# A change to a kernel

A Trainium2 kernel in raw Bass for eight cores. Each change is traced through the code before it is run; then its result is given, and at the end why.

## The inputs

From the reference program:

~~~python
D_MODEL = 1024
BATCH = 4
SEQ = 4096
DEPTH = 1
CHUNK = 64
SSM_INNER = 1024
SSM_HEAD_DIM = 64
SSM_HEADS = SSM_INNER // SSM_HEAD_DIM
SSM_GROUPS = 2
SSM_STATE = 128
SSM_CONV = 4
SSM_CONV_DIM = SSM_INNER + 2 * SSM_GROUPS * SSM_STATE
LRU_WIDTH = 1024
LRU_BLOCKS = 16
LRU_BLOCK = LRU_WIDTH // LRU_BLOCKS
LRU_CONV = 4
LRU_C = 8.0
FFN_DIM = 3072
FFN_CONV = 3
N_BRANCHES = 2
RMS_EPS = 1e-6
IN_SPLITS = (
    SSM_INNER,
    SSM_INNER + SSM_CONV_DIM,
    SSM_INNER + SSM_CONV_DIM + SSM_HEADS,
    SSM_INNER + SSM_CONV_DIM + SSM_HEADS + LRU_WIDTH,
    SSM_INNER + SSM_CONV_DIM + SSM_HEADS + 2 * LRU_WIDTH,
)
N_IN = SSM_INNER + SSM_CONV_DIM + SSM_HEADS + 2 * LRU_WIDTH + N_BRANCHES * D_MODEL
def setup_inputs(seed: int = 0) -> dict:
    key = jax.random.key(seed)
    ks = jax.random.split(key, 32)
    L = DEPTH
    f32 = jnp.float32
    def nrm(k, shape, scale):
        return jax.random.normal(k, shape, f32) * scale
    def gain(k, shape):
        return 1.0 + 0.05 * jax.random.normal(k, shape, f32)
    dt0 = jnp.exp(jax.random.uniform(ks[8], (L, SSM_HEADS), f32, np.log(1e-3), np.log(1e-1)))
    a_c = jax.random.uniform(ks[16], (L, LRU_WIDTH), f32, 0.9, 0.999)
    a0 = a_c ** (1.0 / LRU_C)
    return {
        "x": nrm(ks[0], (BATCH, SEQ, D_MODEL), 1.0),
        "mix_pre_norm": gain(ks[1], (L, D_MODEL)),
        "mix_post_norm": gain(ks[2], (L, D_MODEL)),
        "w_in": nrm(ks[3], (L, D_MODEL, N_IN), D_MODEL ** -0.5),
        "ssm_conv_w": nrm(ks[4], (L, SSM_CONV, SSM_CONV_DIM), SSM_CONV ** -0.5),
        "ssm_conv_b": nrm(ks[5], (L, SSM_CONV_DIM), 0.02),
        "ssm_dt_bias": dt0 + jnp.log(-jnp.expm1(-dt0)),
        "ssm_a_log": jnp.log(jax.random.uniform(ks[6], (L, SSM_HEADS), f32, 1.0, 16.0)),
        "ssm_d": 1.0 + 0.1 * jax.random.normal(ks[7], (L, SSM_HEADS), f32),
        "ssm_norm": gain(ks[9], (L, SSM_INNER)),
        "w_proj_ssm": nrm(ks[10], (L, SSM_INNER, D_MODEL), SSM_INNER ** -0.5),
        "lru_conv_w": nrm(ks[11], (L, LRU_CONV, LRU_WIDTH), LRU_CONV ** -0.5),
        "lru_conv_b": nrm(ks[12], (L, LRU_WIDTH), 0.02),
        "lru_wr": nrm(ks[13], (L, LRU_BLOCKS, LRU_BLOCK, LRU_BLOCK), LRU_BLOCK ** -0.5),
        "lru_br": nrm(ks[14], (L, LRU_BLOCKS, LRU_BLOCK), 0.02),
        "lru_wi": nrm(ks[15], (L, LRU_BLOCKS, LRU_BLOCK, LRU_BLOCK), LRU_BLOCK ** -0.5),
        "lru_bi": nrm(ks[17], (L, LRU_BLOCKS, LRU_BLOCK), 0.02),
        "lru_lambda": jnp.log(a0) - jnp.log1p(-a0),
        "w_proj_lru": nrm(ks[18], (L, LRU_WIDTH, D_MODEL), LRU_WIDTH ** -0.5),
        "gate_b": nrm(ks[19], (L, N_BRANCHES, D_MODEL), 0.02),
        "w_out": nrm(ks[20], (L, D_MODEL, D_MODEL), D_MODEL ** -0.5),
        "ffn_pre_norm": gain(ks[21], (L, D_MODEL)),
        "ffn_post_norm": gain(ks[22], (L, D_MODEL)),
        "w_ffn_up": nrm(ks[23], (L, D_MODEL, 2 * FFN_DIM), D_MODEL ** -0.5),
        "ffn_conv_w": nrm(ks[24], (L, FFN_CONV, 2 * FFN_DIM), FFN_CONV ** -0.5),
        "ffn_conv_b": nrm(ks[25], (L, 2 * FFN_DIM), 0.02),
        "w_ffn_down": nrm(ks[26], (L, FFN_DIM, D_MODEL), FFN_DIM ** -0.5),
    }
~~~

## The kernel

This version passes the check below. Parts that the changes do not touch are left out, as marked.

~~~python
import contextlib
import numpy as np
import ml_dtypes
import concourse.bass as bass
import concourse.mybir as mybir
from concourse.bass_utils import run_bass_kernel_spmd
F32 = mybir.dt.float32
BF16 = mybir.dt.bfloat16
AF = mybir.ActivationFunctionType
ALU = mybir.AluOpType
D = 1024
NIN = 6672
FF = 3072
T = 512
NJ = T // 128
EPS = 1e-6
# ... lines 17 to 23 stand in the diff
XB_LAST = 6
# ... lines 25 to 44 left out
class Tally:
# ... lines 46 to 48 left out
        self.at = {}
        self.known = None
    def up(self, sem, *event, by=1):
        self.n[sem] = self.n.get(sem, 0) + by
        self.at[event] = (sem, self.n[sem])
        return self.sems.get(sem), by
    def same(self, event, as_event):
        self.at[event] = self.at[as_event]
    def on(self, *event):
        if self.known is None:
            return None, 0
        sem, value = self.known[event]
        return self.sems[sem], value
# ... lines 62 to 68 left out
        self.do = engine
        self.past = {}
    def wait_ge(self, sem, value):
        if sem is None or self.past.get(id(sem), 0) >= value:
            return
        self.past[id(sem)] = value
        self.do.wait_ge(sem, value)
SEMS = ["p_norm", "p_in", "p_ssd", "p_lru", "p_mix", "p_ffn",
# ... lines 77 to 82 left out
def build_program():
    nc = bass.Bass("TRN2", target_bir_lowering=False)
    NT = len(MODES)
    NF = MODES.count("F")
    F0 = MODES.index("F")
# ... lines 88 to 93 left out
    dram["w_up"] = nc.dram_tensor("w_up", [D, 2 * FF], F32, kind="ExternalInput").ap()
    dram["w_down"] = nc.dram_tensor("w_down", [FF, D], F32, kind="ExternalInput").ap()
# ... lines 96 to 102 stand in the diff
    wscr = nc.dram_tensor("wscr", [len(GROUPS), 128, 8 * 512], BF16).ap()
    es = contextlib.ExitStack()
    def sb(name, shape, dtype):
# ... lines 106 to 112 stand in the diff
    flag = sb("flag", [128, 1], F32)
    cst = sb("cst", [128, NCST], F32)
    U = tri[:, 0, :]
    G = tri[:, 1, :]
# ... lines 117 to 121 left out
    halo_l = sb("halo_l", [128, 8, 3], F32)
# ... lines 123 to 129 stand in the diff
    h_tok = [sb(f"h_tok{i}", [128, 1024], BF16) for i in range(2)]
# ... lines 131 to 135 left out
    xsT = [regA[:, 4096 + c * T:4096 + (c + 1) * T] for c in range(8)]
# ... lines 137 to 142 left out
    BT = [sb(f"BT{g}", [128, T], BF16) for g in range(2)]
    CT = [sb(f"CT{g}", [128, T], BF16) for g in range(2)]
    B_tok = [sb(f"B_tok{j}", [128, 256], BF16) for j in range(NJ)]
    y_aT = sb("y_aT", [128, 8, T], BF16)
# ... lines 147 to 157 stand in the diff
    xs_dec = sb("xs_dec", [128, 1024], BF16)
    ya_tok = sb("ya_tok", [128, 1024], BF16)
    xsD = sb("xsD", [128, 1024], BF16)
# ... lines 161 to 163 left out
    bank = [pair[i // 2][:, i % 2, :] for i in range(8)]
    bankb = [b.bitcast(BF16) for b in bank]
    resident = {g: slots[g[1]] if g[0] == "xb" else slots[3] if g[1] == 0 else y_aT for g in RESIDENT}
    tally = Tally()
    up, on = tally.up, tally.on
    where = {}
# ... lines 170 to 176 left out
    def hT_of(ti):
        return y_bT if ti in (0, 2) else hT
# ... lines 179 to 203 left out
    def full_chunks(ti):
        return [j for j in range(NJ) if full(ti, j)]
# ... lines 206 to 223 left out
    def pe_program(pe):
        frees = {}
        def take(b, at, *freed):
            for event in frees.get(b, ()):
                pe.wait_ge(*on(*event))
            frees[b] = freed
            where[at] = b
            return bank[b]
        def weights(ti, *g):
            k = len(plan)
            plan.append((ti, g))
            pe.wait_ge(*on("w_in", k))
            return k, slots[k % NSLOT]
# ... lines 237 to 244 left out
        def norm_T(n, ti, j, b):
# ... lines 246 to 252 stand in the diff
            pe.wait_ge(*on("nm_c", 1, ti, NJ - 1))
            pe.wait_ge(*on("wdt"))
            for j in range(NJ):
                for kc in range(8):
                    mm = pe.do.matmul(bank[b][:, j * 16:(j + 1) * 16], hT_of(ti)[:, kc, j * 128:(j + 1) * 128], wdt[:, kc, :],
                                      start=(kc == 0), stop=(kc == 7))
            mm.then_inc(*up("p_norm", "dt", ti))
# ... lines 260 to 266 stand in the diff
                    pe.do.matmul(bank[b][:, 64 + j * 16:80 + j * 16], G, adt[:, j, :], start=True, stop=not later)
                    for i in later:
                        pe.do.matmul(bank[b][:, 64 + j * 16:80 + j * 16], ONES, adt[:, i, :], start=False, stop=(i == later[-1]))
# ... lines 270 to 275 stand in the diff
                b = 2 * (i % 4) + u % 2
# ... lines 277 to 281 left out
            mm.then_inc(*up("p_in", "xb", ti, u0))
        def lx_pair(ti, p, w, pr):
            for ch in (2 * p, 2 * p + 1):
                b = 2 * pr + ch % 2
                take(b, ("lx", ti, ch), ("lx_free", ti, 2 * p))
# ... lines 287 to 293 stand in the diff
            pe.wait_ge(*on("xcb", ti, ch))
            pe.do.matmul(bank[2 * pr], bd[:, ch, :], xcb[ch % 2][:], start=True, stop=True)
            pe.do.matmul(bank[2 * pr + 1], bd[:, 8 + ch, :], xcb[ch % 2][:], start=True, stop=True).then_inc(*up("p_lru", "ri", ti, ch))
        def ly_pair(ti, p, w, pr):
            cs = last_cols(ti)
            for ch in (2 * p, 2 * p + 1):
# ... lines 300 to 323 stand in the diff
            b = 4 + ssd_k[0] % 4
# ... lines 325 to 327 left out
        def front(ti, j):
            js = slice(j * 128, (j + 1) * 128)
            b = ssd_bank(("cb", ti, j), ("cb_m", ti, j))
            for g in range(2):
                mm = pe.do.matmul(bank[b][:, g * 128:(g + 1) * 128], BT[g][:, js], CT[g][:, js], start=True, stop=True)
# ... lines 333 to 341 stand in the diff
            for g in range(2):
                b = ssd_bank(("st", ti, s, g), ("st_a", ti, s, g))
                for j in js:
                    pe.wait_ge(*on("xs_dec", ti, j))
                    rhs = xs_dec if full(ti, j) else xs_tok[j]
                    mm = pe.do.matmul(bank[b], B_tok[j][:, g * 128:(g + 1) * 128], rhs[:, g * 512:(g + 1) * 512],
                                      start=(j == js[0]), stop=(j == js[-1]))
                mm.then_inc(*up("p_ssd", "st", ti, s, g))
        def y_off(ti, j):
            js = slice(j * 128, (j + 1) * 128)
            pe.wait_ge(*on(*state_before(ti, j)))
            for g in range(2):
                b = ssd_bank(("yo", ti, j, g), ("yo_m", ti, j, g))
                pe.do.matmul(bank[b], CT[g][:, js], ssm_state_bf[:, g * 512:(g + 1) * 512],
                             start=True, stop=True).then_inc(*up("p_ssd", "yo", ti, j, g))
        def y_diag(ti, j):
            pe.wait_ge(*on("xdt", ti, j))
# ... lines 359 to 365 stand in the diff
                                      start=False, stop=(e8 == 7))
                mm.then_inc(*up("p_ssd", "yd", ti, j, g))
        def y_T(ti, j):
# ... lines 369 to 375 stand in the diff
            n = cs.stop - cs.start
            for k in range(2):
                take(2 * pr + k, ("mg", ti, m, k), ("mg_t", ti, m))
                mm = fm(bank[2 * pr + k][:, 0:n], w, 256 * k + (m % 2) * 128, hT_of(ti), cs)
            mm.then_inc(*up("p_mix", "mg", ti, m))
        def projections(ti, m, w, pr):
            cs = last_cols(ti)
            n = cs.stop - cs.start
            for k, y_T_ in ((0, y_aT), (1, y_bT)):
                take(2 * pr + k, ("mp", ti, m, k), ("mp_m", ti, m))
                mm = fm(bank[2 * pr + k][:, 0:n], w, 256 * k + (m % 2) * 128, y_T_, cs)
            mm.then_inc(*up("p_mix", "mp", ti, m))
        def w_out(ti):
            k0, w0 = weights(ti, "wo", 0)
# ... lines 390 to 399 left out
        def prefix_tile(ti, mode):
# ... lines 401 to 403 left out
            lx_pair(ti, 1, kept("lx", 0), 3)
# ... lines 405 to 412 stand in the diff
                        ly_pair(ti, p, w, p % 2)
# ... lines 414 to 423 left out
            if mode == "S":
# ... lines 425 to 429 left out
                norm_T(1, ti + 1, 3, 5)
# ... lines 431 to 436 stand in the diff
            y_off(ti, 3)
# ... lines 438 to 440 left out
            for m in range(9):
                if m < 8:
                    if m % 2 == 0:
                        gk, gw = weights(ti, "mg", m // 2)
# ... lines 445 to 447 left out
                if m > 0:
                    if m % 2 == 1:
                        pk, pw = weights(ti, "mp", m // 2)
# ... lines 451 to 458 left out
            for c in range(24):
                if c % 4 == 0:
                    gk, gw = weights(ti, "ug", c // 4)
# ... lines 462 to 474 left out
        def own_tile(ti):
            for h in (2, 0, 1):
                k, w = weights(ti, "xb", h)
                for i, (u0, u1) in enumerate(XB_PAIRS):
                    if u0 // 4 == h:
                        xb_pair(ti, i, w)
# ... lines 481 to 530 stand in the diff
                projections(ti, m, pw, 2 + m % 2)
                tally.same(("w_free", pk), ("mp", ti, m))
            w_out(ti)
            for j in range(NJ):
                norm_T(2, ti, j, 2 * j)
            pe.wait_ge(*on("nm_c", 2, ti, NJ - 1))
            for c in range(24):
                if c % 4 == 0:
                    gk, gw = weights(ti, "ug", c // 4)
# ... lines 540 to 573 left out
        for ti, mode in enumerate(MODES):
# ... lines 575 to 578 left out
    def act_program(act):
        def ACT(out, in_, func, **kw):
            return act.do.activation(out=out, in_=in_, func=func, **kw)
# ... lines 582 to 635 left out
        def xb_out(ti, i):
            u0, u1 = XB_PAIRS[i]
            if MODES[ti] == "S" and u0 == 10:
                tally.same(("xb_fn", ti, u1), ("xb_free", ti, u0))
                return
            for u in (u0, u1):
                act.wait_ge(*on("xb_tap", ti, u, 2))
                dst = xsT[u] if u < 8 else BT[u - 8][:] if u < 10 else CT[u - 10][:]
                ACT(dst, xb_acc(u), AF.Silu).then_inc(*up("a_in", "xb_fn", ti, u))
# ... lines 645 to 694 left out
        def ly_out(ti, p):
            cs = last_cols(ti)
            for ch in (2 * p, 2 * p + 1):
                act.wait_ge(*on("ly", ti, ch))
                ACT(y_bT[:, ch, cs], bank[where["ly", ti, ch]][:, 0:cs.stop - cs.start], AF.Gelu_apprx_tanh).then_inc(*up("a_in", "ly_g", ti, ch))
        def gates_out(ti, m):
# ... lines 701 to 714 left out
            mm.then_inc(*up("a_mix", "mg_t", ti, m))
# ... lines 716 to 725 stand in the diff
            if full(ti, js[-1]):
                act.wait_ge(*on("yo", ti, js[-1], 1))
            ACT(ssm_state_bf[:], ssm_state[:], AF.Copy).then_inc(*up("a_ssd", "st_b", ti, s))
# ... lines 729 to 738 left out
        def y_T_out(ti, j):
            act.wait_ge(*on("yT", ti, j))
            if MODES[ti] == "H":
                act.wait_ge(*on("cv", GID["lx", 1]))
            ACT(y_aT[:, :, j * 128:(j + 1) * 128], bankb[where["yT", ti, j]].rearrange("p (c t) -> p c t", t=128),
                AF.Copy).then_inc(*up("a_ssd", "yT_c", ti, j))
# ... lines 745 to 813 left out
        def own_tile(ti):
            i_f = ti - F0
            if i_f == 0:
                act.wait_ge(*on("flagged"))
                ACT(ssm_state_bf[:], ssm_state[:], AF.Copy).then_inc(*up("a_ssd", "st_flag"))
            for i in range(6):
                xb_in(ti, i)
                if i > 0:
                    xb_out(ti, i - 1)
            lx_in(ti, 0)
            xb_out(ti, 5)
            for j in range(NJ):
# ... lines 826 to 857 stand in the diff
                    wo_r(ti, j)
# ... lines 859 to 863 left out
            for c in range(25):
                if c < 24:
# ... lines 866 to 871 stand in the diff
                    for k in range(2):
# ... lines 873 to 880 stand in the diff
                    ACT(a, a, AF.Gelu_apprx_tanh).then_inc(*up("a_ffn", "ff_g", ti, c - 1))
            act.wait_ge(*on("edge_v", ti))
            ACT(edge_t[:, 0, :, 0, :], edge_t[:, 0, :, 0, :], AF.Gelu_apprx_tanh).then_inc(*up("a_ffn", "edge_g", ti))
# ... lines 884 to 893 left out
                    decays_out(ti + 1)
# ... lines 895 to 901 stand in the diff
        norm_r(1, 0, range(NJ))
        act.wait_ge(*on("const"))
        ACT(cst[:, C_A:C_A + 16], rowb[:, R_ALOG:R_ALOG + 16], AF.Exp).then_inc(*up("a_const", "alog"))
        ACT(cst[:, C_SP:C_SP + 8], cvec[:, O_LAM:O_LAM + 8], AF.Exp, scale=-1.0).then_inc(*up("a_const", "lam0"))
# ... lines 906 to 912 left out
        for ti, mode in enumerate(MODES):
# ... lines 914 to 917 left out
    def dve_program(dve):
        def TT(out, a, b, op):
            return dve.do.tensor_tensor(out=out, in0=a, in1=b, op=op)
# ... lines 921 to 929 left out
        def norm_out(ti, j):
            dve.wait_ge(*on("nm_t", 1, ti, j))
            dve.do.tensor_copy(out=hT[:, :, j * 128:(j + 1) * 128],
                               in_=bankb[where["nm", 1, ti, j]].rearrange("p (c t) -> p c t", t=128)).then_inc(*up("v_norm", "nm_c", 1, ti, j))
        def dt_bias(ti):
            dve.wait_ge(*on("dt", ti))
            TT(dtv[:, :, :], bank[where["dt", ti]][:, 0:64].rearrange("p (j e) -> p j e", e=16),
               rowb[:, R_DTB:R_DTB + 16].unsqueeze(1).broadcast_to([128, 4, 16]), ALU.add).then_inc(*up("v_norm", "dt_b", ti))
# ... lines 938 to 944 stand in the diff
        def conv(st, ti, u0, acc, hc, woff, sem):
            both = (u0, u0 + 1)
            dve.wait_ge(*on(st + "_in", ti, u0))
            for u in both:
                TT(acc(u)[:, 0:3], acc(u)[:, 0:3], hc[:, u, :], ALU.add).then_inc(*up(sem, st + "_pre", ti, u))
# ... lines 950 to 962 left out
        def lx_conv(ti, p):
            conv("lx", ti, 2 * p, xcf, hc_l, O_CWL, "v_lru")
# ... lines 965 to 987 left out
        def lru_ix(ti, p):
            for ch in (2 * p, 2 * p + 1):
                dve.wait_ge(*on("lx_t", ti, ch))
                dve.wait_ge(*on("xcb", ti, ch))
                STT(lru_i(ch), lru_i(ch), 1.0, xcf(ch), ALU.add, ALU.mult).then_inc(*up("v_lru", "lx_ix", ti, ch))
        def lru_b(ti, p):
            for ch in (2 * p, 2 * p + 1):
                dve.wait_ge(*on("lx_m", ti, ch))
                dve.wait_ge(*on("lx_ix", ti, ch))
                TT(lru_i(ch), lru_i(ch), lru_r(ch), ALU.mult).then_inc(*up("v_lru", "lx_b", ti, ch))
# ... lines 998 to 1006 left out
        def lru_y(ti, p):
            cs = last_cols(ti)
# ... lines 1009 to 1012 left out
        def mask(ti, j):
            dve.wait_ge(*on("cb", ti, j))
            TT(cbTm[j % 2][:, :, :], bank[where["cb", ti, j]][:, 0:256].rearrange("p (g l) -> p g l", l=128),
               U.unsqueeze(1).broadcast_to([128, 2, 128]), ALU.mult).then_inc(*up("v_ssd", "cb_m", ti, j))
        def mix_weights(ti, j):
            dve.wait_ge(*on("cb_m", ti, j))
            dve.wait_ge(*on(*MT_by[j % 2]))
# ... lines 1020 to 1034 stand in the diff
                dve.wait_ge(*on("yo_m", ti, j, g))
                TT(ybuf[:, gs], ybuf[:, gs], bank[where["yd", ti, j, g]], ALU.add).then_inc(*up("v_ssd", "yd_a", ti, j, g))
            dve.wait_ge(*on("yd_a", ti, j, 1))
            dve.wait_ge(*on("z_s", ti, j, 1))
# ... lines 1039 to 1069 left out
        def prefix_tile(ti, mode):
# ... lines 1071 to 1074 left out
                    dve.do.tensor_copy(out=bd[:, :, :], in_=bdf).then_inc(*up("v_const", "bd"))
# ... lines 1076 to 1100 left out
            if mode == "S":
# ... lines 1102 to 1110 left out
                decays(ti + 1)
# ... lines 1112 to 1122 stand in the diff
            y_norm(ti, 3)
# ... lines 1124 to 1138 left out
            decays(ti + 1)
# ... lines 1140 to 1165 stand in the diff
                merge(ti, m)
# ... lines 1167 to 1208 left out
            for j in DOWN_J:
                dve.wait_ge(*on("dn_w", ti, 1, j))
                for h, dw in ((0, dw0[j]), (1, dw1(j))):
                    xs = x_tok[j][:, h * 512:(h + 1) * 512]
                    STT(xs, dw, stat[:, R_DN + j:R_DN + j + 1], xs, ALU.mult, ALU.add).then_inc(*up("v_ffn", "out", ti, j))
        h_by = [("ready",), ("ready",)]
        state_by = [("ready",)]
# ... lines 1216 to 1227 stand in the diff
        dve.wait_ge(*on("cst"))
        dve.wait_ge(*on("ready"))
# ... lines 1230 to 1234 left out
        for ti, mode in enumerate(MODES):
# ... lines 1236 to 1239 left out
    def pool_program(pool):
# ... lines 1241 to 1249 left out
        def TT(out, a, b, op):
            return pool.do.tensor_tensor(out=out, in0=a, in1=b, op=op)
# ... lines 1252 to 1265 left out
        def before(ti):
# ... lines 1267 to 1270 left out
            else:
                s, l = ("xb_in", ti - 1, XB_LAST), ("lx_in", ti - 1, 6)
# ... lines 1273 to 1285 stand in the diff
            TT(heads(xsD[:, :]), heads(xs_tok[j]), per_head(rowb[:, R_D:R_D + 16], 16), ALU.mult).then_inc(*up("g_ssd", "xsD", ti, j))
            pool.wait_ge(*on(*mult_by[j % 2]))
            TT(heads(xdt[j % 2][:, :]), heads(xs_tok[j]), per_head(dtv[:, j, :], 16), ALU.mult).then_inc(*up("g_ssd", "xdt", ti, j))
            mult_by[j % 2] = ("yd", ti, j, 1)
            xsD_by[0] = ("yd", ti, j, 1)
        def lru_keep(ti, p):
            for ch in (2 * p, 2 * p + 1):
# ... lines 1293 to 1299 stand in the diff
            bias = cvec[:, O_CBF:O_CBF + 48].rearrange("p (g c k) -> p c g k", g=2, k=1).broadcast_to([128, 24, 2, 2])
            pool.wait_ge(*on("f_in", ti, 23))
# ... lines 1302 to 1313 left out
        pool.do.dma_start(out=wdt[:, :, :], in_=w_view[:, :, 2560:2576]).then_inc(*up("d_wdt", "wdt", by=16))
# ... lines 1315 to 1323 left out
        for t in (ssm_state, ssm_state_bf, lru_h):
# ... lines 1325 to 1337 stand in the diff
        for ti, mode in enumerate(MODES):
            if mode != "F":
                lru_keep(ti, 0)
                lru_keep(ti, 1)
                if mode == "S":
                    lru_keep(ti, 2)
                    lru_keep(ti, 3)
# ... lines 1345 to 1362 stand in the diff
                before(ti + 1)
            edges(ti)
    def sp_program(sp):
        def load_x(ti, j, dst, sem, event):
            sp.do.dma_start(out=dst, in_=dram["x"][ti * T + j * 128:ti * T + (j + 1) * 128, :]).then_inc(*up(f"{sem}{j}", event, ti, j, by=16))
        def store(ti):
            o = (ti - F0) * T
# ... lines 1370 to 1376 stand in the diff
        sp.do.dma_start(out=rowb[:], in_=d_rowb).then_inc(*up("d_const", "const", by=16))
        sp.do.dma_start(out=bdf, in_=d_bd).then_inc(*up("d_bd", "bd_in", by=16))
        for ti in range(F0 - 1):
# ... lines 1380 to 1390 left out
        for k, (ti, g) in enumerate(plan):
# ... lines 1392 to 1425 left out
    tally.known, tally.at, tally.n = tally.at, {}, {}
    where.clear()
    plan.clear()
    tally.sems = {name: es.enter_context(nc.semaphore(name)) for name in SEMS}
# ... lines 1430 to 1438 left out
def prep_shared(inp):
    f = np.float32
    g = lambda k: np.asarray(inp[k], dtype=f)[0]
    sh = {}
# ... lines 1443 to 1451 left out
        for ch in range(8):
# ... lines 1453 to 1483 left out
    rb[:, R_DTB:R_DTB + 16] = g("ssm_dt_bias")[None]
# ... lines 1485 to 1491 stand in the diff
    tri[:, 1, :] = (k[:, None] > k[None, :])
# ... lines 1493 to 1495 left out
def kernel(**inputs):
    x = np.asarray(inputs["x"], dtype=np.float32)
    B, S, _ = x.shape
    sh = prep_shared(inputs)
# ... lines 1500 to 1515 left out
~~~

## The check

Each version is built for the chip and then run in the instruction-level simulator with its race detector on. The run must end, and the outputs must be finite and agree with the reference within bounds. A version can fail by a data race, a semaphore race, a deadlock, NaN or inf, wrong values, a read of memory that it has not written, or a refusal by the build. The simulator fills memory that was never written with NaN and refuses most reads of bytes that still belong to an earlier tile. The race detector takes semaphore waits and drains, with what follows from them, as order. Queue order serves between TensorE's matmuls and transposes, except in the row-tile case below; on another engine it does not order a compute instruction's write after an earlier compute instruction's read, whatever the distance. It also counts as data races, when nothing orders them, two engines on one PSUM bank and 32-partition quadrant, reads included; two matmuls from different row tiles of one tiling mode into one bank and quadrant; and two Pool instructions in which different Q7 cores both read or both write the same 16 partitions, the cores being counted from each operand's start partition. A wait on an engine's compute instruction covers its earlier compute instructions. Most reads of SBUF or PSUM bytes last written under another tensor's name are refused, padding included.

## Change 1, to the kernel above

~~~diff
--- before.py
+++ after.py
@@ -17,7 +17,7 @@
 NSLOT = 4
 O_CWS, O_CBS, O_CWL, O_CBL, O_BR, O_BI, O_LAM, O_GB, O_CWF, O_CBF, NCV = 0, 48, 60, 92, 100, 108, 116, 124, 140, 284, 332
 R_PN1, R_PN2, R_SN, R_W1, R_W2, R_DTB, R_ALOG, R_D, NRB = 0, 1024, 2048, 3072, 4096, 5120, 5136, 5152, 5168
-C_A, C_C4, C_C8, C_SP, C_HB, C_HG, C_LNH, C_EPS, C_EPS4, NCST = 0, 16, 24, 32, 40, 56, 72, 73, 74, 75
+C_A, C_C4, C_C8, C_SP, C_HB, C_HG, C_LNH, C_EPS, C_EPS4, C_A8, NCST = 0, 16, 24, 32, 40, 56, 72, 73, 74, 75, 203
 Q_N1, R_N1, Q_N2, R_N2, Q_O, R_O, Q_G, R_G, Q_D, S_D, R_DN, NST = 0, 4, 8, 12, 16, 20, 24, 32, 40, 48, 52, 56
 MODES = ["S", "S", "S", "H", "F", "F", "F", "F"]
 XB_PAIRS = [(8, 9), (10, 11), (0, 1), (2, 3), (4, 5), (6, 7)]
@@ -96,7 +96,7 @@
     d_bd = nc.dram_tensor("bd", [128, 16, 128], F32, kind="ExternalInput").ap()
     d_cvec = nc.dram_tensor("cvec", [128, NCV], F32, kind="ExternalInput").ap()
     d_rowb = nc.dram_tensor("rowb", [128, NRB], F32, kind="ExternalInput").ap()
-    d_ident = nc.dram_tensor("ident", [128, 128], BF16, kind="ExternalInput").ap()
+    d_ident = nc.dram_tensor("ident", [128, 288], BF16, kind="ExternalInput").ap()
     d_tri = nc.dram_tensor("tri", [128, 3, 128], F32, kind="ExternalInput").ap()
     d_flag = nc.dram_tensor("flag", [128, 1], F32, kind="ExternalInput").ap()
     d_out = nc.dram_tensor("out", [NF * T, D], F32, kind="ExternalOutput").ap()
@@ -106,7 +106,11 @@
         return es.enter_context(nc.sbuf_tensor("s_" + name, list(shape), dtype))
     cvec = sb("cvec", [128, NCV], F32)
     rowb = sb("rowb", [128, NRB], F32)
-    ident = sb("ident", [128, 128], BF16)
+    consts = sb("ident", [128, 288], BF16)
+    ident = consts[:, 0:128]
+    pick = consts[:, 128:144]
+    drop = consts[:, 144:160]
+    never = consts[:, 160:288]
     tri = sb("tri", [128, 3, 128], F32)
     bd = sb("bd", [128, 16, 128], BF16)
     wdt = sb("wdt", [128, 8, 16], BF16)
@@ -123,7 +127,7 @@
     hc_s = sb("hc_s", [128, 12, 3], F32)
     hc_l = sb("hc_l", [128, 8, 3], F32)
     hc_t = sb("hc_t", [128, 2, 12, 3], F32)
-    edge = sb("edge", [128, NF + 1, 24, 2, 4], F32)
+    edge = sb("edge", [128, 2, 24, 2, 4], F32)
     edge_t = sb("edge_t", [128, 3, 24, 2, 2], F32)
     slots = [sb(f"slot{i}", [128, 8, 512], BF16) for i in range(NSLOT)]
     x_tok = [sb(f"x_tok{j}", [128, 1024], F32) for j in range(NJ)]
@@ -147,11 +151,13 @@
     gen = sb("gen", [128, 12, T], F32)
     xcb = [sb(f"xcb{i}", [128, T], BF16) for i in range(2)]
     dtv = sb("dtv", [128, 4, 16], F32)
-    adt = sb("adt", [128, 4, 16], F32)
     dec = sb("dec", [128, 4, 16], F32)
     exb = sb("exb", [128, 3, 4, 16], F32)
-    ue = [sb(f"ue{i}", [128, 4, 128], F32) for i in range(2)]
-    exps = [sb(f"exps{i}", [128, 4, 128], F32) for i in range(2)]
+    exps = [sb(f"exps{i}", [128, 4, 128], F32) for i in range(4)]
+    adt8 = exps[1]
+    adt = adt8[:, :, 0:16]
+    left = exps[0][:, :, :].rearrange("p j l -> p (j l)")
+    acsT = sb("acsT", [128, T], BF16)
     MT = [sb(f"MT{i}", [128, 16, 128], BF16) for i in range(2)]
     cbTm = [sb(f"cbTm{i}", [128, 2, 128], F32) for i in range(2)]
     ybuf = sb("ybuf", [128, 1024], F32)
@@ -246,7 +252,7 @@
             take(b, ("nm", n, ti, j), ("nm_c", n, ti, j))
             pe.wait_ge(*on("nm_h", n, ti, j))
             for kc in range(8):
-                mm = pe.do.transpose(bankb[b][:, kc * 128:(kc + 1) * 128], h_tok[j % 2][:, kc * 128:(kc + 1) * 128], ident[:])
+                mm = pe.do.transpose(bankb[b][:, kc * 128:(kc + 1) * 128], h_tok[j % 2][:, kc * 128:(kc + 1) * 128], ident)
             mm.then_inc(*up("p_norm", "nm_t", n, ti, j))
         def dt_in(ti, b):
             take(b, ("dt", ti), ("dt_b", ti))
@@ -260,7 +266,7 @@
         def decays(ti, b):
             take(b, ("cs", ti), ("cs_e", ti))
             pe.wait_ge(*on("dt_a", ti))
-            pe.do.matmul(bank[b][:, 0:64], U, adt[:, :, :].rearrange("p j e -> p (j e)"), start=True, stop=True)
+            pe.do.matmul(bank[b][:, 0:64].rearrange("p (j e) -> p j e", e=16), U, adt, start=True, stop=True)
             for s, js in enumerate(segments(ti)):
                 for j in js:
                     later = [i for i in js if i > j]
@@ -270,6 +276,13 @@
                 for j in js:
                     mm = pe.do.matmul(bank[b][:, 128 + s * 16:144 + s * 16], ONES, adt[:, j, :], start=(j == js[0]), stop=(j == js[-1]))
             mm.then_inc(*up("p_norm", "cs", ti))
+        def sums(ti, b):
+            take(b, ("at", ti), ("at_r", ti))
+            pe.wait_ge(*on("dt_a", ti))
+            js = full_chunks(ti)
+            for j in js:
+                mm = pe.do.matmul(bank[b][:, j * 128:(j + 1) * 128], adt8[:, j, :], U, start=True, stop=True)
+            mm.then_inc(*up("p_norm", "at", ti))
         def xb_pair(ti, i, w):
             u0, u1 = XB_PAIRS[i]
             for u in (u0, u1):
@@ -287,7 +300,7 @@
                 mm = fm(bank[b], w, (ch % 4) * 128, hT_of(ti), slice(0, T))
             mm.then_inc(*up("p_in", "lx", ti, 2 * p))
         def ri(ti, ch):
-            pr = ch % 2
+            pr = ch % 2 if MODES[ti] != "F" else 1 - ch % 2
             take(2 * pr, ("ri", ti, ch), ("lx_t", ti, ch))
             take(2 * pr + 1, ("ri1", ti, ch), ("lx_t", ti, ch))
             pe.wait_ge(*on("bd"))
@@ -300,24 +313,21 @@
                 b = 2 * pr + ch % 2
                 take(b, ("ly", ti, ch), ("ly_g", ti, ch))
                 fm(bank[b][:, 0:cs.stop - cs.start], w, (ch % 4) * 128, hT_of(ti), cs).then_inc(*up("p_in", "ly", ti, ch))
-        def z_half(ti, h, banks):
-            k, w = weights(ti, "z", h)
-            for i, j in enumerate(full_chunks(ti)):
-                b = banks[i % len(banks)]
-                take(b, ("z", ti, j, h), ("z_s", ti, j, h))
-                for kc in range(8):
-                    mm = pe.do.matmul(bank[b], hT_of(ti)[:, kc, j * 128:(j + 1) * 128], w[:, kc, :], start=(kc == 0), stop=(kc == 7))
-                mm.then_inc(*up("p_in", "z", ti, j, h))
+        def z_chunk(ti, j, h, k, w, b):
+            take(b, ("z", ti, j, h), ("z_s", ti, j, h))
+            for kc in range(8):
+                mm = pe.do.matmul(bank[b], hT_of(ti)[:, kc, j * 128:(j + 1) * 128], w[:, kc, :], start=(kc == 0), stop=(kc == 7))
+            mm.then_inc(*up("p_in", "z", ti, j, h))
             tally.same(("w_free", k), ("z", ti, j, h))
         def to_tokens(ti, j, b):
             take(b, ("xst", ti, j), ("xs_c", ti, j))
             pe.wait_ge(*on("xb_fn", ti, XB_LAST + 1))
             for c in range(8):
-                mm = pe.do.transpose(bankb[b][:, c * 128:(c + 1) * 128], xsT[c][:, j * 128:(j + 1) * 128], ident[:])
+                mm = pe.do.transpose(bankb[b][:, c * 128:(c + 1) * 128], xsT[c][:, j * 128:(j + 1) * 128], ident)
             mm.then_inc(*up("p_ssd", "xst", ti, j))
             take(b + 1, ("bt", ti, j), ("b_c", ti, j))
             for g in range(2):
-                mm = pe.do.transpose(bankb[b + 1][:, g * 128:(g + 1) * 128], BT[g][:, j * 128:(j + 1) * 128], ident[:])
+                mm = pe.do.transpose(bankb[b + 1][:, g * 128:(g + 1) * 128], BT[g][:, j * 128:(j + 1) * 128], ident)
             mm.then_inc(*up("p_ssd", "bt", ti, j))
         ssd_k = [0]
         def ssd_bank(at, *freed):
@@ -333,9 +343,14 @@
             mm.then_inc(*up("p_ssd", "cb", ti, j))
             for q in range(4):
                 b = ssd_bank(("sg", ti, j, q), ("sg_e", ti, j, q))
-                pe.wait_ge(*on("ue", ti, j, q))
+                pe.wait_ge(*on("at_l", ti))
+                sg = bank[b].rearrange("p (e l) -> p e l", l=128)
+                pe.do.matmul(sg, ident, never.unsqueeze(1).broadcast_to([128, 4, 128]), start=True, stop=False)
+                pe.do.matmul(sg, acsT[:, js], drop[:, q * 4:(q + 1) * 4].unsqueeze(2).broadcast_to([128, 4, 128]),
+                             start=False, stop=False)
                 for e4 in range(4):
-                    mm = pe.do.matmul(bank[b][:, e4 * 128:(e4 + 1) * 128], G, ue[q % 2][:, e4, :], start=True, stop=True)
+                    mm = pe.do.matmul(bank[b][:, e4 * 128:(e4 + 1) * 128], pick[:, q * 4 + e4:q * 4 + e4 + 1].broadcast_to([128, 128]), acsT[:, js],
+                                      start=False, stop=(e4 == 3))
                 mm.then_inc(*up("p_ssd", "sg", ti, j, q))
         def state_in(ti, s):
             js = segments(ti)[s]
@@ -359,7 +374,7 @@
             for g in range(2):
                 b = ssd_bank(("yd", ti, j, g), ("yd_a", ti, j, g))
                 pe.wait_ge(*on("MT", ti, j, 2 * g + 1))
-                pe.do.matmul(bank[b], ident[:], xsD[:, g * 512:(g + 1) * 512], start=True, stop=False)
+                pe.do.matmul(bank[b], ident, xsD[:, g * 512:(g + 1) * 512], start=True, stop=False)
                 for e8 in range(8):
                     e = g * 8 + e8
                     mm = pe.do.matmul(bank[b][:, e8 * 64:(e8 + 1) * 64], MT[j % 2][:, e, :], xdt[j % 2][:, e * 64:(e + 1) * 64],
@@ -369,7 +384,7 @@
             b = ssd_bank(("yT", ti, j), ("yT_c", ti, j))
             pe.wait_ge(*on("ya", ti, j, 1))
             for kc in range(8):
-                mm = pe.do.transpose(bankb[b][:, kc * 128:(kc + 1) * 128], ya_tok[:, kc * 128:(kc + 1) * 128], ident[:])
+                mm = pe.do.transpose(bankb[b][:, kc * 128:(kc + 1) * 128], ya_tok[:, kc * 128:(kc + 1) * 128], ident)
             mm.then_inc(*up("p_ssd", "yT", ti, j))
         def gates(ti, m, w, pr):
             cs = last_cols(ti)
@@ -405,8 +420,9 @@
             for j in range(NJ):
                 to_tokens(ti, j, 2 * (j % 2))
             if mode == "H":
-                z_half(ti, 0, (0,))
-                z_half(ti, 1, (1,))
+                for h in range(2):
+                    k, w = weights(ti, "z", h)
+                    z_chunk(ti, 3, h, k, w, h)
                 for h in range(2):
                     k, w = weights(ti, "ly", h)
                     for p in (2 * h, 2 * h + 1):
@@ -431,6 +447,7 @@
                 dt_in(ti + 1, 6)
                 decays(ti + 1, 7)
                 return
+            sums(ti, ssd_k[0] % 4 + 4)
             front(ti, 3)
             ri(ti, 6)
             ri(ti, 7)
@@ -481,50 +498,59 @@
                         tally.same(("w_free", k), ("xb", ti, u0))
             lk, lw = weights(ti, "lx", 0)
             lx_pair(ti, 0, lw, 2)
-            z_half(ti, 0, (6, 7, 0, 1))
+            sums(ti, 6)
+            k, w = weights(ti, "z", 0)
             for j in range(NJ):
-                to_tokens(ti, j, 2)
-            z_half(ti, 1, (6, 7, 0, 1))
+                z_chunk(ti, j, 0, k, w, (7, 0)[j % 2])
+            k, w = weights(ti, "z", 1)
+            for j in range(NJ):
+                to_tokens(ti, j, 2 - 2 * (j % 2))
+                z_chunk(ti, j, 1, k, w, 7 - j % 2)
+            yk, yw = weights(ti, "ly", 0)
+            ly_pair(ti, 0, yw, 1)
             front(ti, 0)
-            for r in range(4):
-                y_off(ti, r)
-                y_diag(ti, r)
-                ri(ti, 2 * r)
-                ri(ti, 2 * r + 1)
+            gk, gw = weights(ti, "mg", 0)
+            gates(ti, 0, gw, 0)
+            y_off(ti, 0)
+            ri(ti, 0)
+            ri(ti, 1)
+            y_diag(ti, 0)
+            for r in range(3):
                 state_in(ti, r)
                 if r == 1:
                     lk, lw = weights(ti, "lx", 1)
-                if r < 3:
-                    lx_pair(ti, r + 1, lw, 0)
-                    if r != 1:
-                        tally.same(("w_free", lk), ("lx", ti, 2 * r + 2))
-                if r % 2 == 0:
-                    yk, yw = weights(ti, "ly", r // 2)
-                ly_pair(ti, r, yw, 1)
-                tally.same(("w_free", yk), ("ly", ti, 2 * r + 1))
-                if r % 2 == 0:
-                    gk, gw = weights(ti, "mg", r // 2)
-                gates(ti, r, gw, 1)
-                tally.same(("w_free", gk), ("mg", ti, r))
-                if r > 0:
-                    y_T(ti, r - 1)
-                if r < 3:
-                    front(ti, r + 1)
+                lx_pair(ti, r + 1, lw, 0)
+                tally.same(("w_free", lk), ("lx", ti, 2 * r + 2))
+                front(ti, r + 1)
+                if r == 1:
+                    yk, yw = weights(ti, "ly", 1)
+                ly_pair(ti, r + 1, yw, 1)
+                tally.same(("w_free", yk), ("ly", ti, 2 * r + 3))
+                if r == 1:
+                    gk, gw = weights(ti, "mg", 1)
+                gates(ti, r + 1, gw, 0)
+                tally.same(("w_free", gk), ("mg", ti, r + 1))
+                y_off(ti, r + 1)
+                y_T(ti, r)
+                ri(ti, 2 * r + 2)
+                ri(ti, 2 * r + 3)
+                y_diag(ti, r + 1)
+            state_in(ti, 3)
             k2, w2 = weights(ti, "mg", 2)
             gates(ti, 4, w2, 0)
             gates(ti, 5, w2, 1)
             tally.same(("w_free", k2), ("mg", ti, 5))
+            k3, w3 = weights(ti, "mg", 3)
+            gates(ti, 6, w3, 3)
             y_T(ti, 3)
+            gates(ti, 7, w3, 0)
+            tally.same(("w_free", k3), ("mg", ti, 7))
             pe.wait_ge(*on("yT_c", ti, 3))
             pe.wait_ge(*on("lx_yb", ti, 7))
             k0, w0 = weights(ti, "mp", 0)
             projections(ti, 0, w0, 2)
-            k3, w3 = weights(ti, "mg", 3)
-            gates(ti, 6, w3, 0)
             projections(ti, 1, w0, 3)
             tally.same(("w_free", k0), ("mp", ti, 1))
-            gates(ti, 7, w3, 1)
-            tally.same(("w_free", k3), ("mg", ti, 7))
             for m in range(2, 8):
                 if m % 2 == 0:
                     pk, pw = weights(ti, "mp", m // 2)
@@ -716,10 +742,10 @@
         def seg_exps(ti, j):
             for q in range(4):
                 act.wait_ge(*on("sg", ti, j, q))
-                act.wait_ge(*on(*exps_by[q % 2]))
-                ACT(exps[q % 2][:, :, :], bank[where["sg", ti, j, q]].rearrange("p (e l) -> p e l", l=128),
+                act.wait_ge(*on(*exps_by[q]))
+                ACT(exps[q][:, :, :], bank[where["sg", ti, j, q]].rearrange("p (e l) -> p e l", l=128),
                     AF.Exp).then_inc(*up("a_ssd", "sg_e", ti, j, q))
-                exps_by[q % 2] = ("MT", ti, j, q)
+                exps_by[q] = ("MT", ti, j, q)
         def state_out(ti, s):
             act.wait_ge(*on("st_a", ti, s, 1))
             js = segments(ti)[s]
@@ -826,32 +852,33 @@
                 z_out(ti, j, 0)
             for j in range(NJ):
                 xs_out(ti, j)
-            for j in range(NJ):
                 z_out(ti, j, 1)
             lx_cast(ti, 0)
+            ly_out(ti, 0)
+            gates_out(ti, 0)
+            lru_gates(ti, 0)
             seg_exps(ti, 0)
             for r in range(4):
-                lru_gates(ti, r)
+                lru_exps(ti, r)
                 if r < 3:
                     lx_in(ti, r + 1)
-                ly_out(ti, r)
-                gates_out(ti, r)
-                if r > 0:
-                    y_T_out(ti, r - 1)
                 y_square(ti, r)
-                lru_exps(ti, r)
                 y_r(ti, r)
                 if r < 3:
+                    seg_exps(ti, r + 1)
                     state_out(ti, r)
                     lx_cast(ti, r + 1)
-                    seg_exps(ti, r + 1)
-                elif ti + 1 < NT:
-                    state_out(ti, r)
+                    ly_out(ti, r + 1)
+                    gates_out(ti, r + 1)
+                    y_T_out(ti, r)
+                    lru_gates(ti, r + 1)
             gates_out(ti, 4)
             gates_out(ti, 5)
             y_T_out(ti, 3)
             gates_out(ti, 6)
             gates_out(ti, 7)
+            if ti + 1 < NT:
+                state_out(ti, 3)
             for j in range(NJ + 2):
                 if j < NJ:
                     wo_out(ti, j)
@@ -866,6 +893,8 @@
                     act.wait_ge(*on("f", ti, c))
                     if c < 4:
                         act.wait_ge(*on("wo_x", ti, NJ - 1))
+                        if i_f > 0:
+                            act.wait_ge(*on("ff_fix", ti - 1))
                     else:
                         act.wait_ge(*on("ff_f", ti, c - 4))
                     ps = pair[c % 4]
@@ -873,8 +902,8 @@
                         o = (k * 24 + c) * 3
                         ACT(f_acc(c, k), ps[:, k, :], AF.Identity, scale=cvec[:, O_CWF + o + 2:O_CWF + o + 3],
                             bias=cvec[:, O_CBF + k * 24 + c:O_CBF + k * 24 + c + 1])
-                    ACT(edge[:, i_f, c, :, 2:4], ps[:, :, 0:2], AF.Copy)
-                    ACT(edge[:, i_f + 1, c, :, 0:2], ps[:, :, T - 2:T], AF.Copy).then_inc(*up("a_ffn", "f_in", ti, c))
+                    ACT(edge[:, i_f % 2, c, :, 2:4], ps[:, :, 0:2], AF.Copy)
+                    ACT(edge[:, (i_f + 1) % 2, c, :, 0:2], ps[:, :, T - 2:T], AF.Copy).then_inc(*up("a_ffn", "f_in", ti, c))
                 if c > 0:
                     a = f_acc(c - 1, 0)
                     act.wait_ge(*on("f_tap", ti, c - 1, 0, 1))
@@ -895,7 +924,7 @@
             act.wait_ge(*on("dn_s", ti))
             rstd(S_D, R_DN, NJ, C_EPS, "a_ffn", "dn_r", ti)
         junk_by = [("ready",)]
-        exps_by = [("ready",), ("ready",)]
+        exps_by = [("ready",)] * 4
         act.wait_ge(*on("ready"))
         for j in range(NJ):
             norm_in(1, 0, j)
@@ -938,7 +967,28 @@
         def dt_a(ti):
             dve.wait_ge(*on("dt_l", ti))
             dve.wait_ge(*on("cst"))
-            TT(adt[:, :, :], dtv[:, :, :], cst[:, C_A:C_A + 16].unsqueeze(1).broadcast_to([128, 4, 16]), ALU.mult).then_inc(*up("v_norm", "dt_a", ti))
+            dve.wait_ge(*on(*adt_by[0]))
+            if MODES[ti] == "S":
+                TT(adt, dtv[:, :, :], cst[:, C_A:C_A + 16].unsqueeze(1).broadcast_to([128, 4, 16]), ALU.mult).then_inc(*up("v_norm", "dt_a", ti))
+                adt_by[0] = ("cs", ti)
+            else:
+                TT(adt8[:, :, :].rearrange("p j (k e) -> p j k e", e=16), dtv[:, :, :].unsqueeze(2).broadcast_to([128, 4, 8, 16]),
+                   cst[:, C_A8:C_A8 + 128].rearrange("p (k e) -> p k e", e=16).unsqueeze(1).broadcast_to([128, 4, 8, 16]),
+                   ALU.mult).then_inc(*up("v_norm", "dt_a", ti))
+                adt_by[0] = ("MT", ti, NJ - 1, 3)
+        def split(ti):
+            js = slice(full_chunks(ti)[0] * 128, T)
+            ps = bank[where["at", ti]]
+            dve.wait_ge(*on("at", ti))
+            dve.wait_ge(*on(*split_by[0]))
+            dve.do.tensor_copy(out=acsT[:, js], in_=ps[:, js]).then_inc(*up("v_norm", "at_h", ti))
+            dve.wait_ge(*on("at_h", ti))
+            TT(left[64:128, js], ps[64:128, js], acsT[64:128, js], ALU.subtract).then_inc(*up("v_norm", "at_r", ti))
+            dve.wait_ge(*on("at_r", ti))
+            dve.do.tensor_copy(out=acsT[64:128, js], in_=left[64:128, js]).then_inc(*up("v_norm", "at_m", ti))
+            dve.wait_ge(*on("at_m", ti))
+            TT(acsT[96:128, js], left[96:128, js], acsT[96:128, js], ALU.subtract).then_inc(*up("v_norm", "at_l", ti))
+            split_by[0] = ("MT", ti, NJ - 1, 3)
         def decays(ti):
             dve.wait_ge(*on("cs_e", ti))
             TT(dec[:, :, :], dtv[:, :, :], exb[:, 1, :, :], ALU.mult).then_inc(*up("v_norm", "dec", ti))
@@ -1020,15 +1070,16 @@
             MT_by[j % 2] = ("yd", ti, j, 1)
             for q in range(4):
                 dve.wait_ge(*on("sg_e", ti, j, q))
-                TT(MT[j % 2][:, q * 4:(q + 1) * 4, :], exps[q % 2][:, :, :],
+                TT(MT[j % 2][:, q * 4:(q + 1) * 4, :], exps[q][:, :, :],
                    cbTm[j % 2][:, q // 2, :].unsqueeze(1).broadcast_to([128, 4, 128]), ALU.mult).then_inc(*up("v_ssd", "MT", ti, j, q))
-        def y_sum(ti, j):
+        def y_scale(ti, j):
             dve.wait_ge(*on(*ybuf_by[0]))
             for g in range(2):
                 gs = slice(g * 512, (g + 1) * 512)
                 dve.wait_ge(*on("yo", ti, j, g))
                 TT(heads(ybuf[:, gs]), heads(bank[where["yo", ti, j, g]]), per_head(exb[:, 0, j, g * 8:(g + 1) * 8], 8),
                    ALU.mult).then_inc(*up("v_ssd", "yo_m", ti, j, g))
+        def y_sum(ti, j):
             for g in range(2):
                 gs = slice(g * 512, (g + 1) * 512)
                 dve.wait_ge(*on("yd", ti, j, g))
@@ -1112,11 +1163,13 @@
                 return
             lru_y(ti, 2)
             xs_decay(ti, 3)
+            split(ti)
             mask(ti, 3)
             mix_weights(ti, 3)
             lru_ix(ti, 3)
             lru_b(ti, 3)
             lru_scan(ti, 3)
+            y_scale(ti, 3)
             y_sum(ti, 3)
             state(ti, 1)
             lru_y(ti, 3)
@@ -1140,26 +1193,29 @@
         def own_tile(ti):
             for i in range(6):
                 xb_conv(ti, i)
+            split(ti)
             lx_conv(ti, 0)
             for j in range(NJ):
                 b_out(ti, j)
             mask(ti, 0)
             xs_decay(ti, 0)
+            y_scale(ti, 0)
             mix_weights(ti, 0)
             for r in range(4):
+                lru_ix(ti, r)
+                state(ti, r)
+                if r < 3:
+                    mask(ti, r + 1)
                 y_sum(ti, r)
+                lru_b(ti, r)
                 if r < 3:
                     lx_conv(ti, r + 1)
-                lru_ix(ti, r)
-                state(ti, r)
-                lru_b(ti, r)
-                if r < 3:
-                    mask(ti, r + 1)
                 lru_scan(ti, r)
                 if r < 3:
                     xs_decay(ti, r + 1)
                 y_norm(ti, r)
                 if r < 3:
+                    y_scale(ti, r + 1)
                     mix_weights(ti, r + 1)
                 lru_y(ti, r)
             for m in range(8):
@@ -1216,12 +1272,18 @@
         xs_dec_by = [("ready",)]
         MT_by = [("ready",), ("ready",)]
         ybuf_by = [("ready",)]
+        adt_by = [("ready",)]
+        split_by = [("ready",)]
         ya_by = [("ready",)]
         dve.wait_ge(*on("const"))
         dve.do.tensor_scalar(out=cst[:, C_HB:C_HB + 16], in0=cvec[:, O_BR:O_BR + 16], scalar1=0.5, scalar2=None, op0=ALU.mult).then_inc(*up("v_const", "c_hb"))
         dve.do.tensor_scalar(out=cst[:, C_HG:C_HG + 16], in0=cvec[:, O_GB:O_GB + 16], scalar1=0.5, scalar2=None, op0=ALU.mult).then_inc(*up("v_const", "c_hg"))
         dve.wait_ge(*on("alog"))
         dve.do.tensor_scalar(out=cst[:, C_A:C_A + 16], in0=cst[:, C_A:C_A + 16], scalar1=-1.0, scalar2=None, op0=ALU.mult).then_inc(*up("v_const", "c_a"))
+        dve.wait_ge(*on("c_a"))
+        dve.wait_ge(*on("ready"))
+        for k in (0, 4, 6):
+            dve.do.tensor_copy(out=cst[:, C_A8 + 16 * k:C_A8 + 16 * k + 16], in_=cst[:, C_A:C_A + 16]).then_inc(*up("v_const", "c_a8"))
         dve.wait_ge(*on("lam"))
         dve.do.tensor_scalar(out=cst[:, C_C4:C_C4 + 8], in0=cst[:, C_SP:C_SP + 8], scalar1=-4.0, scalar2=None, op0=ALU.mult).then_inc(*up("v_const", "c_4"))
         dve.do.tensor_scalar(out=cst[:, C_C8:C_C8 + 8], in0=cst[:, C_SP:C_SP + 8], scalar1=-8.0, scalar2=None, op0=ALU.mult).then_inc(*up("v_const", "cst"))
@@ -1273,13 +1335,6 @@
             taps = [("xb_tap", ti - 1, 7, 2), ("lx_tap", ti - 1, 7, 2)] if ti > 0 else []
             before_tile("hc_s", ti, halo_s, hc_s, 12, O_CWS, s, *taps)
             before_tile("hc_l", ti, halo_l, hc_l, 8, O_CWL, l)
-        def ues(ti, j, qs):
-            pool.wait_ge(*on("dt_a", ti))
-            for q in qs:
-                pool.wait_ge(*on(*ue_by[q % 2]))
-                TT(ue[q % 2][:, :, :], U.unsqueeze(1).broadcast_to([128, 4, 128]),
-                   adt[:, j, q * 4:(q + 1) * 4].unsqueeze(2).broadcast_to([128, 4, 128]), ALU.mult).then_inc(*up("g_ssd", "ue", ti, j, q))
-                ue_by[q % 2] = ("sg", ti, j, q)
         def mults(ti, j):
             pool.wait_ge(*on("xs_c", ti, j))
             pool.wait_ge(*on(*xsD_by[0]))
@@ -1293,7 +1348,7 @@
                 pool.wait_ge(*on("lx_sc", ti, ch))
                 pool.do.tensor_copy(out=lru_h[:, ch:ch + 1], in_=xcf(ch)[:, T - 1:T]).then_inc(*up("g_lru", "lx_hc", ti, ch))
         def edges(ti):
-            e = edge[:, ti - F0, :, :, :]
+            e = edge[:, (ti - F0) % 2, :, :, :]
             def tap(k):
                 w = cvec[:, O_CWF:O_CWF + 144].rearrange("p (g c k) -> p c g k", g=2, k=3)
                 return w[:, :, :, k:k + 1].broadcast_to([128, 24, 2, 2])
@@ -1325,13 +1380,13 @@
             pool.do.memset(t[:], 0.0).then_inc(*up("g_const", "zero0"))
         for t in (halo_s, halo_l):
             pool.do.memset(t[:, :, :], 0.0).then_inc(*up("g_const", "zero0"))
+        pool.do.memset(cst[:, C_A8:C_A8 + 128], 0.0).then_inc(*up("g_const", "zero0"))
         pool.do.memset(cst[:, C_EPS:C_EPS + 1], EPS).then_inc(*up("g_const", "zero0"))
         pool.do.memset(cst[:, C_EPS4:C_EPS4 + 1], 4.0 * EPS).then_inc(*up("g_const", "zero0"))
         pool.do.memset(cst[:, C_LNH:C_LNH + 1], float(np.log(0.5))).then_inc(*up("g_const", "ready"))
         pool.wait_ge(*on("ready"))
         mult_by = [("ready",), ("ready",)]
         xsD_by = [("ready",)]
-        ue_by = [("ready",), ("ready",)]
         pool.wait_ge(*on("const"))
         before(0)
         convert(8)
@@ -1345,18 +1400,15 @@
                     before(ti + 1)
                     convert(8)
                     continue
-                ues(ti, 3, (0, 1, 2, 3))
                 mults(ti, 3)
                 lru_keep(ti, 2)
                 lru_keep(ti, 3)
                 convert(len(todo))
                 before(ti + 1)
                 continue
-            ues(ti, 0, (0, 1, 2, 3))
             mults(ti, 0)
             for r in range(4):
                 if r < 3:
-                    ues(ti, r + 1, (0, 1, 2, 3))
                     mults(ti, r + 1)
                 lru_keep(ti, r)
             if ti + 1 < NT:
@@ -1370,7 +1422,7 @@
             for j in DOWN_J:
                 sp.wait_ge(*on("out", ti, j))
                 sp.do.dma_start(out=d_out[o + j * 128:o + (j + 1) * 128, :], in_=x_tok[j][:]).then_inc(*up(f"d_o{j}", "stored", ti, j, by=16))
-        for out, in_ in ((flag[:], d_flag), (cvec[:], d_cvec), (ident[:], d_ident), (tri[:, :, :], d_tri)):
+        for out, in_ in ((flag[:], d_flag), (cvec[:], d_cvec), (consts[:], d_ident), (tri[:, :, :], d_tri)):
             sp.do.dma_start(out=out, in_=in_).then_inc(*up("d_const", "const", by=16))
         for j in range(NJ):
             load_x(0, j, x_tok[j][:], "d_x", "x_in")
@@ -1485,7 +1537,14 @@
     rb[:, R_ALOG:R_ALOG + 16] = g("ssm_a_log")[None]
     rb[:, R_D:R_D + 16] = g("ssm_d")[None]
     sh["rowb"] = rb
-    sh["ident"] = np.eye(128).astype(ml_dtypes.bfloat16)
+    ident = np.zeros((128, 288), f)
+    ident[:, 0:128] = np.eye(128)
+    for e in range(16):
+        ident[[e, 64 + e, 96 + e], 128 + e] = 1.0
+        ident[[e, 64 + e, 96 + e], 144 + e] = -1.0
+    k = np.arange(128)
+    ident[:, 160:288] = np.where(k[:, None] > k[None, :], -1e30, 0.0)
+    sh["ident"] = ident.astype(ml_dtypes.bfloat16)
     k = np.arange(128)
     tri = np.zeros((128, 3, 128), f)
     tri[:, 0, :] = (k[:, None] <= k[None, :])
~~~

### Trace

**Step 1. The diff, in order.**
- Constants: `C_A8` at 75, `NCST` 203; 75 + 128 = 203.
- `d_ident` grows to [128, 288]. Tensor `consts` has views `ident` 0:128, `pick` 128:144, `drop` 144:160, `never` 160:288.
- `edge` shrinks from NF + 1 slots to 2, indexed modulo 2.
- `adt` and `ue` go. `exps` has four tiles; `adt8` is `exps[1]`, `left` views `exps[0]`; `acsT` is new.
- PE: `decays` reads the strided `adt`; new `sums`; `ri` swaps its bank pairs in F tiles; `z_half` becomes `z_chunk`; `front` builds the segment sums from `acsT`; `own_tile` is reordered.
- ACT: `exps[q]` replaces `exps[q % 2]`; `own_tile` is reordered; `ff_fix` wait added.
- DVE: `dt_a`, `split`, `c_a8`, `y_scale` separated from `y_sum`, `own_tile` reordered.
- Pool: `ues` removed, `C_A8` memset. Host: the new ident columns.

**Step 2. Is the new arithmetic right?** `sums` gives `out[c, l] = sum_k adt8[k, c] U[k, l]`, a running sum. `C_A8` is nonzero for k = 0, 4, 6, so rows 0–15, 64–79 and 96–111 hold heads 0–15, and the host puts `pick` and `drop` on exactly `[e, 64 + e, 96 + e]`. After `split`, rows 0–15 hold the bf16 high part, 64–79 the rounded remainder, 96–111 what is left after that. In `front`, `never` puts -1e30 where p > l, `drop` gives -acs[p], `pick` gives +acs[l]. For p ≤ l the sum is acs[l] − acs[p], as `G` and `ue` gave. For p > l the exponential is 0 where it was 1, and `cbTm` is 0 there. The first matmul starts over all 512 columns and the others accumulate, as the Trainium skill's PSUM page requires. Values agree.

**Step 3. Is `cst[:, C_A8:...]` written before it is read?** Pool's memset precedes the instruction that signals `ready`; DVE waits on `ready` and `c_a`, then copies blocks 0, 4 and 6. `dt_a` waits on `cst`, a later `v_const` event than `c_a8`. Ordered.

**Step 4. Do the aliases of `exps` race?** In S tiles `dt_a` writes `exps[1][:, :, 0:16]` after `cs` of the tile before. For H it writes all of `adt8`; for F it waits on `("MT", ti, NJ - 1, 3)` of the previous tile, which covers the q = 1 read. ACT rewrites `exps[1]` only after `sg(ti, j, 1)`, which PE issues after `decays` and `sums`. `left` is written after `split_by`, and ACT overwrites `exps[0]` after `sg`, behind PE's `at_l` wait. Both reuses are covered.

**Step 5. Are the operands of `split` legal?** `left[64:128]`, `ps[64:128]` and `acsT[64:128]` all start at partition 64; only one is in PSUM. The last subtract has two SBUF inputs, both at 96, so the VectorE quadrant hazard does not arise. Each dependent pair has a wait (`at_h`, `at_r`, `at_m`). H writes columns 384:512 and `front(ti, 3)` reads just those.

**Step 6. Bank of `sums`.** In F it is bank 6, freed by `at_r`; the next taker is `z_chunk` j = 1, h = 1 at 7 − 1 = 6, which waits on it. DVE issues `split` before `lx_conv` and `b_out`, and `sums` needs neither. In H the bank is the one `front`'s `cb` takes next, and DVE has `split` before `mask`. No cycle there.

**Step 7. Start of an F tile: PE against ACT.** The question is whether the two new orders can both advance. PE issues:
- `front(ti, 0)`
- `gates(ti, 0, gw, 0)`
- `y_off(ti, 0)`
- `ri(ti, 0)`, `ri(ti, 1)`
- `y_diag(ti, 0)`

ACT issues `ly_out(ti, 0)`, `gates_out(ti, 0)`, `lru_gates(ti, 0)`, then `seg_exps(ti, 0)`.

`ssd_bank` rotates over four banks with `b = 4 + ssd_k[0] % 4`. The lines after it are left out; one step per call is what the modulo expresses. Let `cb` take ring place 0. Then sg q = 0, 1, 2, 3 take places 1, 2, 3, 0; q = 3 waits for `cb_m`, which DVE's `mask(ti, 0)` supplies. `gates` uses banks 0 and 1 and does not touch the ring. `y_off` g = 0 is the next call, place 1, whose last owner registered `("sg_e", ti, 0, 0)`. So `take` makes PE wait on `sg_e(ti, 0, 0)` before `y_off`, and hence before `ri(ti, 0)`.

`sg_e(ti, 0, 0)` is raised only in `seg_exps(ti, 0)`, which ACT reaches after `lru_gates(ti, 0)`.

**Step 8. Does `lru_gates` need `ri`?** Its body is left out, so this has to be fixed by printed lines. `ri` frees its banks by `lx_t`. In the passing version, `ri(2r)` used banks 0 and 1, and `lx_pair(ti, r + 1, lw, 0)` then took banks 0 and 1, so it waited on `lx_t(2r)`. Old ACT order was `lru_gates(ti, r)`, `lx_in(ti, r + 1)`, ..., `lru_exps(ti, r)`. `lx_in(r + 1)` needs that `lx_pair`, so `lx_t(2r)` had to be raised before `lx_in(r + 1)`, which excludes `lru_exps`. It cannot come from `lx_cast(ti, 0)` either, which stood before `seg_exps(ti, 0)`, while the old `ri(0)` followed `y_off(0)` and its `sg_e` waits. That leaves `lru_gates` as the reader of the `ri` banks. Since it reads what `ri` writes on another engine, in race-free code, it must wait for `ri`.

**Step 9. Closing the ring.** ACT stands in `lru_gates(ti, 0)` waiting for `ri(ti, 0)`. PE stands before `y_off(ti, 0)` waiting for `sg_e(ti, 0, 0)`. Can `wait_ge` drop PE's wait through `past`? Only if PE had already waited for an equal or higher `a_ssd` value, and that would have to be an ACT event at or after this one, itself unreachable. Both queues take instructions in order, and neither DVE nor Pool raises `sg_e` or `ri`. In the old order ACT ran `seg_exps(ti, 0)` first, which broke the ring. The cycle holds on every schedule.

**Step 10. Later trips and other places.** For r = 0 ACT has `seg_exps(ti, 1)` before `lru_gates(ti, 1)`, and PE has `y_off(ti, 1)` before `ri(ti, 2)`, so the inner trips agree; only the lead-in is crossed. `y_scale` ahead of `mix_weights` is consistent with PE's `y_off` before `y_diag`. For the two-slot `edge`, ACT waits `ff_fix(ti - 1)`; its producer is left out.

**Step 11. Weighing.** S and H tiles show nothing that fails earlier: aliases, constants and bank handovers there are ordered. At the first F tile (ti = 4), PE and ACT should block on each other, with DVE stuck behind in `y_scale(ti, 0)`. The forecast is a deadlock, certain under any timing, met before any output of the F tiles is stored.

Verdict before the run: it deadlocks (chance of passing: 4 in 100).

### Result

The version deadlocked.

~~~text
DeadlockException: Deadlock detected!
simulate(): machine quiescent with 5 timeline(s) still parked — deadlock:
  Core 0: PE waits for SP, SP waits for PE.
  Core 0: PE is stuck at I-2710 (EventSemaphore, just before kernel.py:249): d_slot1 (Sem143) is 128 and must be >= 144. SP I-17292 (DMACopy, kernel.py:1450) would add 16, but comes 1 instruction after I-17291, where SP is stuck; 35 more instructions would add to it.
  Core 0: SP is stuck at I-17291 (EventSemaphore, just before kernel.py:1450): p_in (Sem101) is 67 and must be >= 68. PE I-2782 (Matmult, kernel.py:249) would add 1, but comes 72 instructions after I-2710, where PE is stuck; 86 more instructions would add to it.
  Core 0: ACT is stuck at I-10441 (EventSemaphore, just before kernel.py:607): p_mix (Sem104) is 17 and must be >= 18. PE I-2727 (Matmult, kernel.py:249) would add 1, but comes 17 instructions after I-2710, where PE is stuck; 79 more instructions would add to it.
  Core 0: PL is stuck at I-16921 (EventSemaphore, just before kernel.py:1313): p_ssd (Sem102) is 65 and must be >= 69. PE I-2729 (Matmult, kernel.py:370) would add 1, but comes 19 instructions after I-2710, where PE is stuck; 210 more instructions would add to it.
  Core 0: DVE is stuck at I-14070 (EventSemaphore, just before kernel.py:949): p_ssd (Sem102) is 65 and must be >= 66. PE I-2729 (Matmult, kernel.py:370) would add 1, but comes 19 instructions after I-2710, where PE is stuck; 210 more instructions would add to it.
~~~

## Trying a fix

PE needs `d_slot1` at 144, the ninth load; SP holds it for `p_in` 68, raised 72 instructions after PE's stop. Likely the load is `("mg", 0)` of the first F tile. Counting from `("xb", 2)` as k, `("lx", 0)` is k+3 and `("mg", 0)` k+7: one slot. Moving `gates(ti, 0, gw, 0)` ahead of the last `lx` use set it off. Requesting `z` 0 first separates them without moving compute. Three hidden crossings need mending. Steps 7 to 9 give `seg_exps` against `lru_gates`. `cb` of r+1 retakes the bank of `yd` g=0, freed by `y_sum`, now behind `mask`. Likely `y_T(ti, 3)`, ring call 47, takes bank 7 after `gates(ti, 6, w3, 3)`, while ACT runs `y_T_out` first.

~~~diff
--- before.py
+++ after.py
@@ -497,8 +497,8 @@
                         xb_pair(ti, i, w)
                         tally.same(("w_free", k), ("xb", ti, u0))
+            k, w = weights(ti, "z", 0)
             lk, lw = weights(ti, "lx", 0)
             lx_pair(ti, 0, lw, 2)
             sums(ti, 6)
-            k, w = weights(ti, "z", 0)
             for j in range(NJ):
                 z_chunk(ti, j, 0, k, w, (7, 0)[j % 2])
@@ -857,6 +857,6 @@
             ly_out(ti, 0)
             gates_out(ti, 0)
+            seg_exps(ti, 0)
             lru_gates(ti, 0)
-            seg_exps(ti, 0)
             for r in range(4):
                 lru_exps(ti, r)
@@ -875,6 +875,6 @@
             gates_out(ti, 4)
             gates_out(ti, 5)
+            gates_out(ti, 6)
             y_T_out(ti, 3)
-            gates_out(ti, 6)
             gates_out(ti, 7)
             if ti + 1 < NT:
@@ -1205,7 +1205,7 @@
                 lru_ix(ti, r)
                 state(ti, r)
+                y_sum(ti, r)
                 if r < 3:
                     mask(ti, r + 1)
-                y_sum(ti, r)
                 lru_b(ti, r)
                 if r < 3:
~~~

With `z` 0 at k+3 and `lx` 0 at k+4, `mg` 0 reuses a finished slot, and `lx` 1 follows the last use of `lx` 0. ACT supplies `sg_e` before it needs `ri`, DVE frees the `yd` bank before it needs `cb`, and ACT drains `gates` 6 before `y_T`. Slot and ring counts stay the same. The risk is in left-out bodies: a buffer wait inside `lru_gates` or `gates_out`, a race on `edge`, or a bank that `ri` swapped. Chance of passing: 66 in 100.

The patched version passed the check.

The run confirms that the patched orders complete and agree with the reference; it was not run on a chip. The patch cures the fault. On PE it moves only the request for `z` 0. On ACT it puts `seg_exps(ti, 0)` ahead of `lru_gates(ti, 0)` and `gates_out(ti, 6)` ahead of `y_T_out(ti, 3)`, and on DVE it puts `y_sum(ti, r)` ahead of `mask(ti, r + 1)`. No hunk ran alone, so the run does not prove the last three needed. The ring step and the start bank behind "ring call 47, takes bank 7" are guesses at left-out lines.

## Why change 1 failed

With `slots[k % NSLOT]` and `NSLOT = 4`, a request reuses the slot of the request four before it, so the last use of that slab has to stand before the new request on PE. In the change mg 0 takes the slot of lx 0, and PE waits for its load before it issues `lx_pair(ti, 1, lw, 0)`, the last use of lx 0. The messages fit this: after PE's stop come a p_mix event and then `y_off`, which is the order behind `gates(ti, 0, gw, 0)`, and the next p_in event in the printed order is that `lx_pair`. The SP loop that holds the load is left out, but the message shows its wait on p_in. The kernel before the change had the same distance between lx 0 and mg 0, but ran `lx_pair` for r = 0 before requesting ly 0 and mg 0.

The other three crossings follow one rule, and no run reached them: where a queue waits for a bank's release, the queue that releases it has to reach the release before anything that needs a later instruction of the waiting queue. Before the change ACT ran `seg_exps(ti, 0)` ahead of `lru_gates`, DVE ran `y_sum(ti, r)` ahead of `mask(ti, r + 1)`, and PE issued `y_T(ti, 3)` ahead of `gates` 6, as ACT did. Both rules are the code's own waits, so a chip would hang too.

The trace in hindsight. The outcome was forecast rightly, but from a wrong first cause: the trace never counted the weight slots. Step 9's "ACT stands in `lru_gates(ti, 0)`" is false: ACT waits for p_mix 18, likely in `gates_out`. "PE stands before `y_off(ti, 0)`" is false: I-2710 precedes I-2729. Step 11's "PE and ACT should block on each other" is false: PE waits for SP. Step 10's "only the lead-in is crossed" is false: with one ring step per call, `cb` of chunk 1 waits for `yd_a`, which DVE issues after `mask(ti, 1)`. The end of the tile is crossed too if `y_T(ti, 3)` falls on bank 6 or 7. The cycle of steps 7 to 9 is real on the printed orders but not run; it rests on the left-out `lru_gates` and ring step, and the patched version lacks it. DVE in `y_scale` is borne out, likely.

To carry over. When a change reorders weight requests over a few rotating slots, number the requests, and check for each that the last use of the slab that held its slot before (here, four requests earlier) is issued before PE waits for the new one.
